# A change to a kernel

A Trainium2 kernel in raw Bass. Each change is traced through the code before it is run; then its result is given, and at the end why.

## The inputs

From the reference program:

~~~python
D_MODEL = 1024
BATCH = 1
SEQ = 256
DEPTH = 1
GRID_W = 64
CTX_LEN = 256
EPS = 1e-6
ROPE_THETA = 10000.0
Q_BLOCK = 128
DIFF_HEADS = 4
DIFF_HEAD_DIM = 64
DIFF_V_DIM = 2 * DIFF_HEAD_DIM
DIFF_WIDTH = DIFF_HEADS * DIFF_V_DIM
DIFF_SCALE = DIFF_HEAD_DIM ** -0.5
MLA_HEADS = 4
MLA_NOPE = 128
MLA_ROPE = 64
MLA_V = 128
MLA_Q_RANK = 256
MLA_KV_RANK = 128
MLA_WIDTH = MLA_HEADS * MLA_V
MLA_SCALE = (MLA_NOPE + MLA_ROPE) ** -0.5
MIX_WIDTH = DIFF_WIDTH + MLA_WIDTH
ROPE_PAIRS = DIFF_HEAD_DIM // 4
IN_SPLITS = (DIFF_HEADS * 2 * DIFF_HEAD_DIM,
             DIFF_HEADS * 2 * DIFF_HEAD_DIM,
             DIFF_HEADS * DIFF_V_DIM,
             MLA_Q_RANK,
             MLA_KV_RANK,
             MLA_ROPE)
IN_COLS = sum(IN_SPLITS)
N_EXPERTS = 32
TOP_K = 4
D_FF = 1024
SWIGLU_LIMIT = 7.0
SWIGLU_ALPHA = 1.702
MOE_BLOCK = 128
POOL_WINDOWS = (2, 4, 8, 16)
POOL_GROUP = D_MODEL // 8
POOL_WIDTH = len(POOL_WINDOWS) * POOL_GROUP
DIL_HEADS_PER_GROUP = 4
S5_CH = 16
def setup_inputs(seed=0):
    out = dict(first_inputs(seed))
    for name, value in second_inputs(seed + 1).items():
        if name != "x":
            out[name + "_2"] = value
    return out
def setup_inputs(seed=0):
    import zlib
    import numpy as np
    out = dict(_drawn_inputs(seed))
    spreads = {}
    factors = {'attn_norm_w': 3.099,
     'q_norm_w': 8.0,
     'kv_norm_w': 8.0,
     'lambda_q1': 3.338,
     'lambda_q2': 200.0,
     'lambda_k2': 3.135,
     'subln_w': 3.532,
     'router_b': 10.663,
     'b1': 8.0,
     'b2': 8.0,
     'attn_norm_g_2': 4.152,
     'pool_scale_2': 6.681,
     's5_a_re_2': 64.0,
     's5_a_im_2': 31.4,
     's5_log_dt_2': 33.096,
     's5_b_re_2': 43.752,
     's5_b_im_2': 44.896,
     's5_c_re_2': 44.16,
     's5_c_im_2': 43.416,
     'ffn_norm_g_2': 13.331,
     'final_norm_g_2': 22.829,
     'rel_bias_2': 3.505}
    for name, (base, spread) in spreads.items():
        noise = np.random.default_rng([zlib.crc32(name.encode()), seed]).standard_normal(out[name].shape)
        drawn = base * np.exp(spread * noise) if base else spread * noise
        out[name] = jnp.asarray(drawn.astype(out[name].dtype))
    for name, factor in factors.items():
        out[name] = (out[name] * factor).astype(out[name].dtype)
    return out
~~~

## The kernel

This version passes the check below. Parts that the changes do not touch are left out, as marked.

~~~python
from contextlib import ExitStack
import concourse.bass as bass
from concourse import mybir
ALU = mybir.AluOpType
ACT = mybir.ActivationFunctionType
F32 = mybir.dt.float32
AX_X = mybir.AxisListType.X
EPS = 1e-6
NS = 8
NX = 7
N1 = 4
SLOT = 2048
WHOLE = [(0, 1), (2, 3), (4, 5), (6, 7), (NS + 6, NS + 5), (NS + 4, NS + 3), (NS + 2, NS + 1), (NS + NX, NS + NX + 1), (NS + NX + 2, NS + NX + 3)]
NE = 32
S = 128
# ... lines 16 to 19 left out
    at = 0
# ... lines 21 to 33 left out
        one = Waits(self.eng)
        one.seen = dict(self.seen)
        return one
    def wait_ge(self, sem, value):
        if value > self.seen.get(id(sem), 0):
            self.eng.wait_ge(sem, value)
            self.seen[id(sem)] = value
# ... lines 41 to 43 left out
    def count(self, ins):
        ins.then_inc(self.sem, 1)
        self.n += 1
        return self.n
    def wait(self):
        self.waits.wait_ge(self.sem, self.n)
class Group:
    def __init__(self, bank, n, room, use):
        self.bank, self.n, self.room, self.use = bank, n, room, use
class Load:
    def __init__(self, slot, fill, after, src, m, n, rank=None, added=0, part=None):
        self.added, self.part, self.slots = added, part, None
        self.slot, self.fill, self.after, self.src, self.m, self.n, self.rank = slot, fill, after, src, m, n, rank
# ... lines 57 to 63 left out
        self.banks, self.at = list(banks), -1
# ... lines 65 to 67 left out
    def group(self, key, bank=None, moved=True, parts=1):
        bank = self.next_bank() if bank is None else bank
        self.n += parts
        room = self.uses[bank]
        self.uses[bank] += 1 if moved else 0
        self.groups[key] = Group(bank, self.n, room, self.uses[bank])
        return bank
# ... lines 75 to 87 left out
    def weight(self, key, src, n, per=4, homes=None):
# ... lines 89 to 95 left out
        first = slots[0]
        self.fills[first] = self.fills.get(first, 0) + 1
        after = max(self.spent_at.get(i, 0) for i in slots)
# ... lines 99 to 111 left out
        for one in self.weights[key][1]:
# ... lines 113 to 117 left out
        old = self.homes[k:] + self.homes[:k]
        self.homes, self.turn, self.held = old[:len(old) - fresh] + self.held + old[len(old) - fresh:], 0, []
    def spent(self, key):
        for one in self.weights[key][1]:
            self.spent_at[one.slot] = self.n
def build(nc, I, out):
    ctx = ExitStack()
    with ctx:
# ... lines 126 to 136 left out
        AR = 30280
        TOP = AR - 2048
        arena = sb("arena", AR)
        PS = ctx.enter_context(nc.psum_tensor("PS", [128, 4096], F32))
# ... lines 141 to 149 left out
        at = [0, 0]
# ... lines 151 to 179 left out
        ident = C("ident")
        xv = xT[:, :].rearrange("p (k t) -> p k t", k=8)
        pe_done = sem("pe_done")
        moved = [sem(f"bank_moved{i}") for i in range(8)]
# ... lines 184 to 198 left out
        plan = Plan(range(NS))
        plan.rotate(range(8))
        G, T, RMS = plan.groups, plan.ticks, {}
        def psum(key, a=0, b=512):
            g = G[key].bank * 512
            return PS[:, g + a:g + b]
        def rms_plan(key, K, n, bank=None):
# ... lines 206 to 294 left out
        sums = {}
# ... lines 296 to 325 left out
        ROPE_FROM = {"dq": (128, 0, 256), "dk": (128, 256, 512), "kr": (64, 256, 512), "qr": (64, 0, 256)}
        ROTS_PRE = {"score": [0, 1, 2, 3], "turn": [4], "value": [5], "mcol": [6]}
        pre_turns = {k: -1 for k in ROTS_PRE}
        ROPES, PBUF = [s[1:] for s in PRE if s[0] == "rope"], []
# ... lines 330 to 412 left out
        TURNS = [s for s in PRE if s[0] == "turn"]
# ... lines 414 to 439 left out
            def room(g):
                w.wait_ge(moved[g.bank], g.room)
# ... lines 442 to 1030 left out
        at[0] = KEPT_TOP
# ... lines 1032 to 1062 left out
        plan.homes = [(4, 5), (6, 7)] + [(NS + i, NS + i - 1) for i in (6, 4, 2)] + [(NS, NS + NX + N1)]
        plan.held = [(0, 1), (2, 3)]
        plan.turn = 0
# ... lines 1066 to 1120 left out
        def plan_experts(x, p, steps):
            p.rotate(range(4, 8))
            for s in steps:
# ... lines 1124 to 1151 left out
                elif kind == "down":
                    for k in range(0, 8, 2):
                        if k % 4 == 0 and not (fixed and k == 0):
                            at = slice(k * 128, k * 128 + 512)
# ... lines 1156 to 1193 left out
        more = Plan([])
        more.homes = WHOLE[:7] + [(NS, NS + NX + N1)]
# ... lines 1196 to 1198 left out
        MORE.pe_done, MORE.moved, MORE.slot_in = sem("pe_done_more"), [sem(f"bank_moved_more{i}") for i in range(8)], {i: sem(f"slot_in_more{i}") for i in sorted({one.slot for one in more.loads})}
        EXPERTS.pe_done, EXPERTS.moved, EXPERTS.slot_in = pe_done, moved, slot_in
        def tensor_route(pe, w):
            def room(g):
                w.wait_ge(moved[g.bank], g.room)
# ... lines 1204 to 1218 left out
        def tensor_experts(pe, w, x, steps):
# ... lines 1220 to 1223 left out
            def room(g):
                w.wait_ge(x.moved[g.bank], g.room)
# ... lines 1226 to 1231 left out
            for s in steps:
                kind = s[0]
                if kind == "gather":
# ... lines 1235 to 1239 left out
                    for c in range(2):
                        room(g_of["gx", i, c])
                        for j in range(4):
                            for t in range(2):
                                f = (2 * c + j // 2) * 256
                                of = hm[t][:, f:f + 256].rearrange("t (p a) -> t a p", a=2)
                                m = pe.matmul(bank(("gx", i, c), j * S, (j + 1) * S), of[:, j % 2, :], sel[:, t, :], start=t == 0, stop=t == 1, skip_group_check=True)
                        m.then_inc(x.pe_done, 1)
                elif kind == "gates":
                    i = s[1]
                    r0, lanes, first, width = x.units[i]
# ... lines 1251 to 1257 left out
                elif kind == "up":
                    _, i, k = s
                    r0, lanes, first, width = x.units[i]
                    rows = [slice(n * width, (n + 1) * width) for n in range(lanes)]
# ... lines 1262 to 1281 left out
                elif kind == "down":
                    i = s[1]
                    r0, lanes, first, width = x.units[i]
                    rows = [slice(n * width, (n + 1) * width) for n in range(lanes)]
# ... lines 1286 to 1307 left out
                elif kind == "flip":
                    i = s[1]
                    for c in range(2):
                        w.wait_ge(x.acted, 2 * i + c + 1)
                        room(g_of["flip", i, c])
                        for j in range(4):
                            of = um[c].rearrange("t (p a) -> t a p", a=4)
# ... lines 1315 to 1370 left out
        def scalar_experts(act, w, own, x, steps):
# ... lines 1372 to 1375 left out
            for s in steps:
# ... lines 1377 to 1414 left out
                elif kind == "b2":
                    for c in range(4):
                        g = g_of["b2", c]
                        w.wait_ge(pe_done, g.n)
                        act.activation(yacc[:, 2 * c:2 * c + 2, :], bank(("b2", c)).rearrange("p (a b) -> p a b", a=2), ACT.Copy).then_inc(moved[g.bank], 1)
# ... lines 1420 to 1483 left out
        def vector_experts(dve, w, own, x, steps):
# ... lines 1485 to 1488 left out
            for s in steps:
                kind = s[0]
                if kind == "pick":
                    i = s[1]
                    r0, lanes, first, width = x.units[i]
# ... lines 1494 to 1497 left out
                    for t in range(2):
                        io = iota1[:, first:first + width].unsqueeze(1).to_broadcast([128, lanes, width])
                        of = at_of[:, t, r0:r0 + lanes].unsqueeze(2).to_broadcast([128, lanes, width])
# ... lines 1501 to 1505 left out
                elif kind == "gates":
                    i = s[1]
                    r0, lanes, first, width = x.units[i]
# ... lines 1509 to 1516 left out
                    for n in range(lanes):
                        rows = slice(n * width, (n + 1) * width)
# ... lines 1519 to 1579 left out
                    own.count(dve.scalar_tensor_tensor(out=krow[0:32, :], in0=bank(("count",), 0, 32)[0:32, :], scalar=32.0, in1=keyrow[0:32, :], op0=ALU.mult, op1=ALU.add))
                    own.count(dve.tensor_scalar(kcol[0:32, :], bank(("count",), 32, 33)[0:32, :], 32.0, keycol[0:32, :], ALU.mult, ALU.add))
                    dve.tensor_copy(ccol[0:32, :], bank(("count",), 32, 33)[0:32, :]).then_inc(moved[g.bank], 1)
# ... lines 1583 to 1623 left out
        def load_all(sp, w, loads, done, filled):
            known = {}
            for one in loads:
# ... lines 1627 to 1639 left out
                rows = src.rearrange("e (p j) n -> p e (j n)", p=128)[:, :, a:a + one.m * SLOT]
                sp.dma_start(slot_view(one.slot, one.m).unsqueeze(1), rows).then_inc(filled[one.slot], 16)
# ... lines 1642 to 1651 left out
        by_use = sorted(range(NS), key=lambda i: plan.spent_at[i])
        plan.slots, gate_slots, plan.turn = by_use[0:6], by_use[6:], 0
        at[0] = 0
# ... lines 1655 to 1661 stand in the diff
        ysT, ysb, ydl, ypl = take(4, 256), take(4, 256), take(2, 256), take(4, 256)
        Ct, St = take(4, 256), take(4, 256)
        bt, cc = take(2, 512), take(2, 512)
# ... lines 1665 to 1670 stand in the diff
        gst = [slot_view(i).rearrange("p (k t) -> p k t", k=8) for i in gate_slots]
        ct = scr[:, 0:1024].rearrange("p (a b) -> p a b", a=2)
        ctmp = scr[:, 1024:1536]
        hr, xr, xi, tm = [scr[:, i * 512:(i + 1) * 512].rearrange("p (a b) -> p a b", a=2) for i in range(4)]
        g1 = scr[:, 0:1024].rearrange("p (a b) -> p a b", a=4)
        sgl = [scr[:, 1024:1280], scr[:, 1280:1536]]
        dmx, dden = [sm() for _ in range(8)], [sm() for _ in range(8)]
        at[0] = 0
# ... lines 1679 to 1688 left out
        s5_in, tab_in, T_in = sem("s5_factors_in"), sem("tab_in"), [sem(f"T_in{i}") for i in range(2)]
        stick_z, stick_s, stick_e, stick_w = sem("stick_z"), sem("stick_s"), sem("stick_e"), sem("stick_w")
        dil_max, dil_exp, dil_p = sem("dil_max"), sem("dil_exp"), sem("dil_p")
# ... lines 1692 to 1696 left out
        x2_square, ff_root, out_square = sem("x2_square"), sem("ff_root"), sem("out_square")
# ... lines 1698 to 1703 stand in the diff
        def projV_steps(name, c0, n):
            for j in range(0, n, 512):
                for t in range(2):
                    yield [("projV", name, c0, n, j, t)]
        def gate_steps(bi):
            for f in range(8):
                yield [("gate", bi, f)]
        def filler_steps():
            yield from projT_steps("lq", 512, 6)
            yield from projT_steps("lk", 1280, 6)
            yield from projV_steps("lv", 2048, 768)
            yield from projT_steps("pu", 0, 4)
            first = [("poolmix",)]
            for one in gate_steps(2):
                yield first + one
                first = []
            yield from gate_steps(1)
            first = [("poolprod",)]
            for f in range(8):
                yield first + [("branch", 0, f)]
                first = []
        def attention_steps():
            for a in (0, 2):
# ... lines 1727 to 1740 stand in the diff
            for q in range(4):
                for hp in range(2):
                    yield left + [("s5body", q, hp)]
                    left = [("s5out", q, hp)]
                left.append(("s5y", q))
            yield left + [("gelu",)]
# ... lines 1747 to 1751 left out
        for one in projT_steps("sq", 2816, 4):
            POST += one
        put(rec)
        for one in projT_steps("sk", 3328, 4):
# ... lines 1756 to 1758 left out
        for n, one in enumerate(projV_steps("sv", 3840, 512)):
# ... lines 1760 to 1762 left out
        for n, one in enumerate(filler_steps()):
# ... lines 1764 to 1769 left out
        for one in att:
            POST += one
        POST += [("kept", 0, j) for j in range(0, 8, 2)]
        POST += [("glu", f) for f in range(4)]
        POST += [("kept", 1, j) for j in range(0, 8, 2)]
        POST += [("branch", 3, f) for f in range(8)]
        POST += [("x2", 0)]
        for f in range(1, 8):
# ... lines 1778 to 1784 stand in the diff
            turn_of[name] += 1
            return ROTS[name][turn_of[name] % len(ROTS[name])]
# ... lines 1787 to 1793 left out
        for s in POST:
# ... lines 1795 to 1806 left out
            elif kind == "projT":
                _, name, c0, tiles, j = s
# ... lines 1809 to 1815 left out
            elif kind == "projV":
                _, name, c0, n, j, t = s
# ... lines 1818 to 1853 left out
            elif kind == "poolprod":
                plan.weight("pool_w", I["pool_w"], 128)
                for i in range(0, 4, 2):
                    both = from_rot("b")
                    plan.group(("poolp", i), both)
                    plan.group(("poolp", i + 1), both)
                    G["poolp", i + 1].room = G["poolp", i].room
# ... lines 1861 to 1876 stand in the diff
                    s5_bank = from_rot("o")
                for j in range(2):
                    plan.group(s + (j,), from_rot("b"))
# ... lines 1880 to 1902 left out
        plan.slots = oldest[0:2] + gate_slots + oldest[2:]
        plan.turn = 0
# ... lines 1905 to 1931 left out
        plan.group(("outfactor",))
# ... lines 1933 to 1948 stand in the diff
            return 2 * q + hp + 1
        def tensor_post(pe, w):
            def tile(key, k, a, b):
                per, mine = plan.weights[key]
                one = mine[k // per]
# ... lines 1954 to 1956 left out
            def room(g):
                w.wait_ge(moved[g.bank], g.room)
# ... lines 1959 to 1977 left out
            for s in POST:
# ... lines 1979 to 2004 left out
                elif kind == "projT":
                    _, name, c0, tiles, j = s
# ... lines 2007 to 2013 left out
                elif kind == "projV":
                    _, name, c0, n, j, t = s
# ... lines 2016 to 2042 left out
                elif kind == "kept":
                    _, i_, f = s
# ... lines 2045 to 2052 stand in the diff
                            one = G["stick", h, 2]
                            w.wait_ge(moved[one.bank], one.use)
                    room(G[s])
                    for q in range(2):
                        a = (f + q) % 4 * 128
                        for k in range(K):
                            i = pe.matmul(psum(s, q * 256, (q + 1) * 256), tile(("wkept", i_, f // 4), k, a, a + 128), yt[:, k, :], start=k == 0, stop=k == K - 1, skip_group_check=True)
# ... lines 2060 to 2063 left out
                        room(G["poolp", n])
                        pe.matmul(psum(("poolp", n), n % 2 * 256, n % 2 * 256 + 256), tile("pool_w", n, 0, 128), ypl[:, n, :], start=True, stop=True, skip_group_check=True).then_inc(pe_done, 1)
# ... lines 2066 to 2072 stand in the diff
                        room(G[s])
                        pe.matmul(psum(s, 0, 256), sbk[:, h, 0:128], sbq[:, h, :], start=True, stop=True, skip_group_check=True)
                        pe.matmul(psum(s, 256, 384), sbk[:, h, 128:256], sbq[:, h, 128:256], start=True, stop=True, skip_group_check=True).then_inc(pe_done, 1)
                    elif i_ == 1:
# ... lines 2077 to 2079 left out
                        pe.matmul(psum(s, 128, 256), ones, st[:, 256:384], start=False, stop=True, skip_group_check=True)
                        pe.matmul(psum(s, 256, 384), C("tri"), st[:, 256:384], start=True, stop=True, skip_group_check=True).then_inc(pe_done, 1)
                    else:
                        w.wait_ge(stick_w, h + 1)
                        for t in range(2):
                            w.wait_ge(moved[G["sv", 0, t].bank], G["sv", 0, t].use)
# ... lines 2086 to 2147 stand in the diff
                    a = f % 2 * 128
# ... lines 2149 to 2213 left out
        def scalar_post(act, w, own):
            def norm_squares(key, tiles, to):
# ... lines 2216 to 2221 left out
                act.activation(to, psum(("rms", key), 0, 256), ACT.Sqrt, scale=1.0 / 1024, bias=eps).then_inc(moved[g.bank], 1)
            w.wait_ge(pe_done, MAIN_N)
            for k in range(8):
                one = EXPERTS.plan.groups["y", LAST, k // 2]
                w.wait_ge(moved[one.bank], one.use)
                act.activation(xw[:, k, :], xv[:, k, :], ACT.Copy, scale=fin_attn[:, k:k + 1]).then_inc(fin_ready, 1)
            for k in range(8):
                act.activation(sqx[k], xv[:, k, :], ACT.Square).then_inc(fin_square, 1)
            for s in POST:
# ... lines 2231 to 2236 left out
                elif kind == "spread":
                    w.wait_ge(pe_done, g.n)
                    act.activation(rows2, psum(s).rearrange("p (a b) -> p a b", a=2), ACT.Copy).then_inc(moved[g.bank], 1)
                elif kind == "projT":
                    _, name, c0, tiles, j = s
                    w.wait_ge(pe_done, g.n)
                    act.activation(proj_dest(name)[:, j:j + 2, :], psum(s).rearrange("p (a b) -> p a b", a=2), ACT.Copy).then_inc(moved[g.bank], 1)
                elif kind == "projV":
                    _, name, c0, n, j, t = s
                    m = min(512, n - j)
                    w.wait_ge(pe_done, g.n)
                    act.activation(proj_dest(name)[:, t, j:j + m], psum(s, 0, m), ACT.Copy).then_inc(moved[g.bank], 1)
# ... lines 2249 to 2252 left out
                elif kind == "branch":
                    n = T["branch", s[1:]]
                    w.wait_ge(pe_done, g.n)
                    if n > 3:
                        old = BRANCHES[n - 4]
                        if old[1] == 0:
                            w.wait_ge(moved[G[old].bank], G[old].use)
                        else:
                            w.wait_ge(mg_ready, T["mg", old[1:]])
# ... lines 2262 to 2269 stand in the diff
                        if i >= 2:
                            w.wait_ge(stick_w, h - 1)
                        act.activation(z, psum(s, 0, 384), ACT.Copy, scale=128 ** -0.5).then_inc(moved[g.bank], 1)
                        w.wait_ge(moved[g.bank], g.use)
                        own.count(act.activation(e_, z, ACT.Abs))
                        own.wait()
                        own.count(act.activation(e_, e_, ACT.Exp, scale=-1.0))
                        own.wait()
# ... lines 2278 to 2300 stand in the diff
                        w.wait_ge(pe_done, G["poolp", n | 1].n)
                        act.activation(ypl[:, n, :], psum(("poolp", n), n % 2 * 256, n % 2 * 256 + 256), ACT.Copy, scale=Pm("pscale", n)).then_inc(moved[one.bank], 1)
# ... lines 2303 to 2313 left out
                elif kind == "x2":
# ... lines 2315 to 2321 left out
                    act.activation(hw[:, f, :], xv[:, f, :], ACT.Copy, scale=Pm("ffn2_w", f)).then_inc(hw_ready, 1)
            g = G["x2norm",]
            w.wait_ge(pe_done, g.n)
            act.activation(ff_r[0], psum(("x2norm",), 0, 2), ACT.Sqrt, scale=1.0 / 1024, bias=eps).then_inc(moved[g.bank], 1)
            g = G["x2factor",]
            w.wait_ge(pe_done, g.n)
            act.activation(rff, psum(("x2factor",), 0, 256), ACT.Copy).then_inc(moved[g.bank], 1)
# ... lines 2329 to 2341 left out
            for i in range(4):
                w.wait_ge(moved[G["acc", i].bank], G["acc", i].use)
                act.activation(sqf[i].rearrange("p (a b) -> p a b", a=2), xv[:, 2 * i:2 * i + 2, :], ACT.Square).then_inc(out_square, 1)
                for k in range(max(2 * i, 5), 2 * i + 2):
                    w.wait_ge(out_square, i + 1)
                    act.activation(xv[:, k, :], xv[:, k, :], ACT.Copy, scale=Pm("fin2_w", k)).then_inc(out_scaled, 1)
            g = G["outnorm",]
            w.wait_ge(pe_done, g.n)
            act.activation(ff_r[1], psum(("outnorm",), 0, 2), ACT.Sqrt, scale=1.0 / 1024, bias=eps).then_inc(moved[g.bank], 1)
            g = G["outfactor",]
            w.wait_ge(pe_done, g.n)
            act.activation(rff, psum(("outfactor",), 0, 256), ACT.Copy).then_inc(moved[g.bank], 1)
        def vector_post(dve, w, own):
# ... lines 2355 to 2363 left out
            for s in POST:
                kind = s[0]
                g = G.get(s)
                if kind == "norm":
# ... lines 2368 to 2377 left out
                    for n in range(4):
                        dve.tensor_scalar(fin_d[n], ident, fin_r[:, n:n + 1], None, ALU.mult).then_inc(fin_root, 1)
# ... lines 2380 to 2412 left out
                elif kind == "kept":
                    _, i_, f = s
# ... lines 2415 to 2425 left out
                    merged.wait()
# ... lines 2427 to 2441 stand in the diff
                    elif i_ == 1:
                        w.wait_ge(pe_done, g.n)
                        dve.tensor_tensor(z, z, psum(s, 0, 384), ALU.subtract).then_inc(moved[g.bank], 1)
                        w.wait_ge(moved[g.bank], g.use)
                        dve.tensor_tensor(z, z, C("mneg"), ALU.add).then_inc(stick_e, 1)
# ... lines 2447 to 2484 stand in the diff
                    def v32(v):
# ... lines 2486 to 2488 left out
                    own.count(dve.tensor_tensor(v32(cc[:, 0, :]), v32(ct[:, 0, :]), b32(cfr), ALU.mult))
# ... lines 2490 to 2499 left out
                elif kind == "s5body":
                    _, q, hp = s
# ... lines 2502 to 2534 left out
                    dve.tensor_tensor(xr, xr, tm, ALU.add).then_inc(s5_h, 1)
# ... lines 2536 to 2556 left out
            def factor(n, key):
# ... lines 2558 to 2564 left out
                dve.tensor_scalar(ffd[0], ident, ff_r[n][:, 0:1], None, ALU.mult).then_inc(ff_root, 1)
                dve.tensor_scalar(ffd[1], ident, ff_r[n][:, 1:2], None, ALU.mult).then_inc(ff_root, 2)
# ... lines 2567 to 2606 left out
        def pool_post(pool, w, own):
            experts_done(w)
            w.wait_ge(skew_out, 16)
            for s in POST:
# ... lines 2611 to 2619 left out
                elif s[0] == "s5body" and s[2] and s[1] < 3:
# ... lines 2621 to 2623 left out
                    for v, x in enumerate((Ct, St)):
                        pool.dma_start(x, tabs[q + 1, v].rearrange("p (a b) -> p a b", a=4)).then_inc(tab_in, 16)
                elif s[0] == "bias_of":
# ... lines 2627 to 2634 stand in the diff
                        pool.dma_start(Tr[hs % 2][:, a, :], rows.rearrange("(p n) -> p n", n=383)[:, 0:256]).then_inc(T_in[hs % 2], 16)
# ... lines 2636 to 2664 left out
        slot_in.update((i, sem(f"slot_in{i}")) for i in sorted({one.slot for one in plan.loads}))
# ... lines 2666 to 2684 left out
        def vector(dve):
# ... lines 2686 to 2691 left out
            with dve.If(dve.value_load(most[0:1, 0:1], min_val=0, max_val=512) > S):
                inside = Waits(dve)
                first_done(inside)
                mine = Order(inside, dve_own_more)
                mine.count(dve.memset(yacc, 0.0))
                mine.wait()
# ... lines 2698 to 2732 left out
        def sync(sp):
# ... lines 2734 to 2746 left out
            for i, (mine, more_of) in enumerate(((2, 0), (4, 0), (5, 1), (5, 3))):
                w.wait_ge(out_ready, mine)
# ... lines 2749 to 2797 left out
    for g, (win, dil) in enumerate(((128, 1), (512, 4), (2048, 16))):
# ... lines 2799 to 2848 left out
~~~

## The check

Each version is built for the chip and then run in the instruction-level simulator with its race detector on. The run must end, and the outputs must be finite and agree with the reference within bounds. A version can fail by a data race, a semaphore race, a deadlock, NaN or inf, wrong values, a read of memory that it has not written, or a refusal by the build. The simulator fills memory that was never written with NaN and refuses most reads of bytes that still belong to an earlier tile.

## Change 1, to the kernel above

~~~diff
--- before.py
+++ after.py
@@ -1655,7 +1655,9 @@
         rows2 = take(2, 256)
         xn = take(8, 256)
         us = take(4, 256)
+        sb_at = at[0]
         sbq, sbk, sbv = take(4, 256), take(4, 256), take(2, 512)
+        dil_more = arena[:, sb_at:sb_at + 3072]
         dlq, dlk, dlv = take(6, 256), take(6, 256), take(2, 768)
         pu = take(4, 256)
         Tr = [take(3, 256) for _ in range(2)]
@@ -1665,6 +1667,8 @@
         scr = take(2048)
         wide = [take(768) for _ in range(2)]
         turned = [take(768) for _ in range(2)]
+        dil_x = wide + [dil_more[:, i * 768:(i + 1) * 768] for i in range(2)]
+        dil_t = turned + [dil_more[:, i * 768:(i + 1) * 768] for i in (2, 3)]
         mgf = take(2048)
         mg = mgf.rearrange("p (k t) -> p k t", k=8)
         gs = [take(256) for _ in range(3)]
@@ -1698,6 +1702,9 @@
         out_pair, out_scaled, out_ready, out_more = sem("out_pair"), sem("out_scaled"), sem("out_ready"), sem("out_more")
         hw_ready, hn_ready, post_root = sem("hw_ready"), sem("hn_ready"), sem("post_root")
         POST = []
+        DUOS = [(p, t) for p in range(2) for t in range(2)]
+        DILS = [(2 * p + q, t) for p, t in DUOS for q in range(2)]
+        SHARES = [[(q, g, g * 128) for g in range(3)] for q in range(2)], [[(q, g, g * 256) for g in range(2)] for q in range(2)] + [[(q, 2, q * 256) for q in range(2)]]
         def projT_steps(name, c0, tiles):
             for j in range(0, tiles, 2):
                 yield [("projT", name, c0, tiles, j)]
@@ -1727,14 +1734,24 @@
                 for i in range(3):
                     for h in (a, a + 1):
                         yield [("stick", h, i)]
-            first = []
-            for hs in range(4):
-                if hs in (1, 2):
-                    first.append(("bias_of", hs + 1))
-                for i in range(3):
-                    for t in range(2):
-                        yield first + [("dil", hs, t, i)]
-                        first = []
+            turns = {u: [[("dturn", 2 * u[0] + q, u[1])] for q in range(2)] for u in DUOS}
+            a, b, c, d = DUOS
+            yield [("dscore",) + a]
+            yield []
+            yield [("dscore",) + b]
+            yield from turns[a]
+            yield [("dval",) + a]
+            yield [("bias_of", 2), ("bias_of", 3)] + turns[b][0]
+            yield turns[b][1]
+            yield [("dscore",) + c]
+            yield [("dval",) + b]
+            yield []
+            yield from turns[c]
+            yield [("dscore",) + d]
+            yield [("dval",) + c]
+            yield []
+            yield from turns[d]
+            yield [("dval",) + d]
         def recurrence_steps():
             yield [("s5init",), ("bias_of", 0), ("bias_of", 1)]
             left = []
@@ -1778,7 +1795,6 @@
             POST += [("x2", f), ("x2sum", f - 1)]
         KEPT = {0: (2, 768, 4), 1: (1, 512, 2)}
         BRANCH = {0: (0, 4), 3: (1280, 4)}
-        PARTS = [(0, 3)], [(0, 2), (2, 3)]
         ROTS = {"f": [0, 1], "a": [2, 3, 4], "b": [5, 6], "o": [7]}
         turn_of = {k: -1 for k in ROTS}
         def from_rot(name):
@@ -1861,16 +1877,14 @@
                 plan.spent("pool_w")
             elif kind == "stick":
                 plan.group(s, from_rot("a"))
-            elif kind == "dil":
-                _, hs, t, i = s
-                if i == 0:
-                    for a, _ in PARTS[t]:
-                        plan.group(s + (a,), from_rot("a"))
-                elif i == 1:
-                    for a in range(0, 3 * (t + 1), 3):
-                        plan.group(s + (a,), from_rot("a"))
-                else:
-                    plan.group(s, from_rot("a"))
+            elif kind == "dscore":
+                for n in range(len(SHARES[s[2]])):
+                    plan.group(s + (n,), from_rot("a"))
+            elif kind == "dturn":
+                for a in range(0, 3 * (s[2] + 1), 3):
+                    plan.group(s + (a,), from_rot("a"))
+            elif kind == "dval":
+                plan.group(s, from_rot("a"))
             elif kind == "s5body":
                 _, q, hp = s
                 if hp == 0:
@@ -1933,16 +1947,7 @@
         xw = mg
         fin_d = [gs[n // 2][:, n % 2 * 128:n % 2 * 128 + 128] for n in range(4)]
         sqx = [(wide + turned)[k // 3][:, k % 3 * 256:k % 3 * 256 + 256] for k in range(8)]
-        wide_of, kinds = {}, [s for s in POST if s[0] in ("stick", "dil") and s[-1] == 0]
-        for i, s in enumerate(kinds):
-            wide_of[s[:-1]] = i
-        turned_of = {}
-        for s in POST:
-            if (s[0] == "stick" and s[-1] == 0) or (s[0] == "dil" and s[-1] == 1):
-                turned_of[s[:-1]] = len(turned_of)
-        AT_WIDE, AT_TURNED = list(wide_of), list(turned_of)
         BRANCHES = [s for s in POST if s[0] == "branch"]
-        DILS = [s[1:3] for s in POST if s[0] == "dil" and s[-1] == 0]
         def proj_dest(name):
             return {"us": us, "sq": sbq, "sk": sbk, "lq": dlq, "lk": dlk, "pu": pu, "sv": sbv, "lv": dlv}[name]
         def s5_key(q, hp):
@@ -2045,8 +2050,8 @@
                     K = KEPT[i_][2]
                     yt = ydl if i_ else ysb
                     if i_:
-                        for hs, t in DILS:
-                            one = G["dil", hs, t, 2]
+                        for u in DUOS:
+                            one = G[("dval",) + u]
                             w.wait_ge(moved[one.bank], one.use)
                     else:
                         for h in range(4):
@@ -2066,7 +2071,7 @@
                 elif kind == "stick":
                     _, h, i_ = s
                     hc = slice(h * 128, h * 128 + 128)
-                    st = turned[turned_of["stick", h] % 2]
+                    st = turned[h % 2]
                     if i_ == 0:
                         for name in ("sq", "sk"):
                             w.wait_ge(moved[G[name, h].bank], G[name, h].use)
@@ -2086,62 +2091,69 @@
                         room(G[s])
                         pe.matmul(psum(s, 0, 256), sbv[:, 0, hc], st[:, 0:256], start=True, stop=False, skip_group_check=True)
                         pe.matmul(psum(s, 128, 256), sbv[:, 1, hc], st[:, 256:384], start=False, stop=True, skip_group_check=True).then_inc(pe_done, 1)
-                elif kind == "dil":
-                    _, hs, t, i_ = s
-                    rows = slice((hs % 2) * 64, (hs % 2) * 64 + 64)
-                    nk, nb = 128 * (t + 1), 3 * (t + 1)
-                    unit = ("dil", hs, t)
-                    x = wide[wide_of[unit] % 2]
-                    if i_ == 0:
-                        for a, e in PARTS[t]:
-                            room(G[s + (a,)])
-                            for g in range(a, e):
-                                h = g * 4 + hs
-                                for name in ("lq", "lk"):
-                                    w.wait_ge(moved[G[name, h // 2].bank], G[name, h // 2].use)
-                                i = pe.matmul(psum(s + (a,), (g - a) * nk, (g - a + 1) * nk), dlq[rows, h // 2, t * 128:(t + 1) * 128], dlk[rows, h // 2, 0:nk], start=True, stop=True, skip_group_check=True)
-                            i.then_inc(pe_done, 1)
-                    elif i_ == 1:
-                        w.wait_ge(dil_p, DILS.index((hs, t)) + 1)
+                elif kind == "dscore":
+                    _, p, t = s
+                    nk = 128 * (t + 1)
+                    for name in ("lq", "lk"):
+                        for g in range(3):
+                            w.wait_ge(moved[G[name, 2 * g + p].bank], G[name, 2 * g + p].use)
+                    for n in range(len(SHARES[t])):
+                        room(G[s + (n,)])
+                    for g in range(3):
+                        for q in range(2):
+                            n, c = [(n, c) for n, share in enumerate(SHARES[t]) for q_, g_, c in share if (q_, g_) == (q, g)][0]
+                            rows = slice(q * 64, q * 64 + 64)
+                            i = pe.matmul(psum(s + (n,), c, c + nk), dlq[rows, 2 * g + p, t * 128:(t + 1) * 128], dlk[rows, 2 * g + p, 0:nk], start=True, stop=True, skip_group_check=True)
+                            if (q, g, c) == SHARES[t][n][-1]:
+                                i.then_inc(pe_done, 1)
+                elif kind == "dturn":
+                    _, hs, t = s
+                    n = DILS.index((hs, t))
+                    w.wait_ge(dil_p, n + 1)
+                    for a in range(0, 3 * (t + 1), 3):
+                        room(G[s + (a,)])
+                        for b in range(3):
+                            i = pe.transpose(psum(s + (a,), b * 128, (b + 1) * 128), dil_x[n % 4][:, (a + b) * 128:(a + b + 1) * 128], ident)
+                        i.then_inc(pe_done, 1)
+                elif kind == "dval":
+                    _, p, t = s
+                    nb = 3 * (t + 1)
+                    for q in range(2):
                         for a in range(0, nb, 3):
-                            room(G[s + (a,)])
-                            for b in range(3):
-                                i = pe.transpose(psum(s + (a,), b * 128, (b + 1) * 128), x[:, (a + b) * 128:(a + b + 1) * 128], ident)
-                            i.then_inc(pe_done, 1)
-                    else:
-                        pt = turned[turned_of[unit] % 2]
-                        for a in range(0, nb, 3):
-                            one = G[unit + (1, a)]
+                            one = G["dturn", 2 * p + q, t, a]
                             w.wait_ge(moved[one.bank], one.use)
-                        for j in (0, 512):
-                            for n in range(2):
-                                w.wait_ge(moved[G["lv", j, n].bank], G["lv", j, n].use)
-                        room(G[s])
-                        for b in range(nb):
-                            g, kb = b // (t + 1), b % (t + 1)
-                            h = g * 4 + hs
-                            i = pe.matmul(psum(s, 0, 128)[rows, :], dlv[:, kb, h * 64:(h + 1) * 64], pt[:, b * 128:(b + 1) * 128], start=b == 0, stop=b == nb - 1, skip_group_check=True)
-                        i.then_inc(pe_done, 1)
+                    for j in (0, 512):
+                        for n in range(2):
+                            w.wait_ge(moved[G["lv", j, n].bank], G["lv", j, n].use)
+                    room(G[s])
+                    for b in range(nb):
+                        g, kb = b // (t + 1), b % (t + 1)
+                        for q in range(2):
+                            h = g * 4 + 2 * p + q
+                            pt = dil_t[DILS.index((2 * p + q, t)) % 4]
+                            i = pe.matmul(psum(s, 0, 128)[q * 64:q * 64 + 64, :], dlv[:, kb, h * 64:(h + 1) * 64], pt[:, b * 128:(b + 1) * 128], start=b == 0, stop=b == nb - 1, skip_group_check=True)
+                    i.then_inc(pe_done, 1)
                 elif kind == "s5body":
                     _, q, hp = s
                     w.wait_ge(s5_in, 64)
                     w.wait_ge(moved[G["us", q].bank], G["us", q].use)
                     for j in range(2):
-                        n = hp * 2 + j
                         room(G[s + (j,)])
-                        for v in range(2):
+                    for v in range(2):
+                        for j in range(2):
+                            n = hp * 2 + j
                             i = pe.matmul(psum(s + (j,), v * 256, (v + 1) * 256), bt[32 * n:32 * n + 32, v, q * 128:(q + 1) * 128], us[32 * n:32 * n + 32, q, :], start=True, stop=True, skip_group_check=True)
-                        i.then_inc(pe_done, 1)
+                            if v:
+                                i.then_inc(pe_done, 1)
                 elif kind == "s5out":
                     _, q, hp = s
                     w.wait_ge(s5_h, s5_key(q, hp))
                     room(G[s])
-                    for j in range(2):
-                        n = hp * 2 + j
-                        o = psum(s, 0, 256)[32 * n:32 * n + 32, :]
-                        c = slice((q * 4 + n) * 32, (q * 4 + n) * 32 + 32)
-                        pe.matmul(o, cc[:, 0, c], hr[:, j, :], start=True, stop=False, skip_group_check=True)
-                        i = pe.matmul(o, cc[:, 1, c], xr[:, j, :], start=False, stop=True, skip_group_check=True)
+                    for v, of in enumerate((hr, xr)):
+                        for j in range(2):
+                            n = hp * 2 + j
+                            c = slice((q * 4 + n) * 32, (q * 4 + n) * 32 + 32)
+                            i = pe.matmul(psum(s, 0, 256)[32 * n:32 * n + 32, :], cc[:, v, c], of[:, j, :], start=v == 0, stop=v == 1, skip_group_check=True)
                     i.then_inc(pe_done, 1)
                 elif kind == "glu":
                     f = s[1]
@@ -2262,8 +2274,7 @@
                     act.activation(gs[(n - 1) % 3], psum(s, 0, 256), ACT.Sigmoid).then_inc(gate_s, 1)
                 elif kind == "stick":
                     _, h, i_ = s
-                    unit = ("stick", h)
-                    i = wide_of[unit]
+                    i = h
                     z, e_ = wide[i % 2][:, 0:384], wide[i % 2][:, 384:768]
                     if i_ == 0:
                         w.wait_ge(pe_done, g.n)
@@ -2278,23 +2289,28 @@
                         act.activation(e_, e_, ACT.Ln, bias=1.0).then_inc(stick_z, 1)
                     elif i_ == 1:
                         w.wait_ge(stick_e, h + 1)
-                        act.activation(turned[turned_of[unit] % 2][:, 0:384], z, ACT.Exp).then_inc(stick_w, 1)
-                elif kind == "dil":
-                    _, hs, t, i_ = s
+                        act.activation(turned[h % 2][:, 0:384], z, ACT.Exp).then_inc(stick_w, 1)
+                elif kind == "dscore":
+                    _, p, t = s
+                    for q in range(2):
+                        n = DILS.index((2 * p + q, t))
+                        w.wait_ge(dil_max, n + 1)
+                        xx = dil_x[n % 4][:, 0:384 * (t + 1)]
+                        act.activation(xx, xx, ACT.Exp, bias=dmx[n], accum_out=dden[n]).then_inc(dil_exp, 1)
+                elif kind == "dturn":
+                    _, hs, t = s
                     n = DILS.index((hs, t))
-                    unit = ("dil", hs, t)
-                    if i_ == 0:
-                        w.wait_ge(dil_max, n + 1)
-                        xx = wide[wide_of[unit] % 2][:, 0:384 * (t + 1)]
-                        act.activation(xx, xx, ACT.Exp, bias=dmx[n], accum_out=dden[n]).then_inc(dil_exp, 1)
-                    elif i_ == 1:
-                        i = turned_of[unit]
-                        old = AT_TURNED[i - 2]
-                        for a in range(0, 3 * (t + 1), 3):
-                            one = G[s + (a,)]
-                            w.wait_ge(pe_done, one.n)
-                            w.wait_ge(pe_done, G[old + (2,)].n)
-                            act.activation(turned[i % 2][:, a * 128:(a + 3) * 128], psum(s + (a,), 0, 384), ACT.Copy).then_inc(moved[one.bank], 1)
+                    if n < 2:
+                        w.wait_ge(pe_done, G["stick", 2 + n, 2].n)
+                    elif n < 4:
+                        w.wait_ge(pe_done, G["stick", 3, 2].n)
+                    else:
+                        old = DILS[n - 4]
+                        w.wait_ge(pe_done, G["dval", old[0] // 2, old[1]].n)
+                    for a in range(0, 3 * (t + 1), 3):
+                        one = G[s + (a,)]
+                        w.wait_ge(pe_done, one.n)
+                        act.activation(dil_t[n % 4][:, a * 128:(a + 3) * 128], psum(s + (a,), 0, 384), ACT.Copy).then_inc(moved[one.bank], 1)
                 elif kind == "poolprod":
                     for n in range(4):
                         one = G["poolp", n]
@@ -2427,15 +2443,13 @@
                     merged.count(dve.tensor_tensor(mg[:, f:f + 2, :], mg[:, f:f + 2, :], gk, ALU.add))
                 elif kind == "stick":
                     _, h, i_ = s
-                    unit = ("stick", h)
-                    i = turned_of[unit]
-                    z, e_ = wide[wide_of[unit] % 2][:, 0:384], wide[wide_of[unit] % 2][:, 384:768]
-                    st = turned[i % 2][:, 0:384]
+                    z, e_ = wide[h % 2][:, 0:384], wide[h % 2][:, 384:768]
+                    st = turned[h % 2][:, 0:384]
                     if i_ == 0:
                         w.wait_ge(rest_in, 16)
                         w.wait_ge(stick_z, h + 1)
-                        if i >= 2:
-                            w.wait_ge(pe_done, G[AT_TURNED[i - 2] + (2,)].n)
+                        if h >= 2:
+                            w.wait_ge(pe_done, G["stick", h - 2, 2].n)
                         own.count(dve.scalar_tensor_tensor(out=st, in0=z, scalar=0.0, in1=e_, op0=ALU.max, op1=ALU.add))
                         own.wait()
                         dve.tensor_tensor(st, st, C("m01"), ALU.mult).then_inc(stick_s, 1)
@@ -2447,38 +2461,46 @@
                     else:
                         w.wait_ge(pe_done, g.n)
                         dve.tensor_copy(ysb[:, h, :], psum(s, 0, 256)).then_inc(moved[g.bank], 1)
-                elif kind == "dil":
-                    _, hs, t, i_ = s
-                    unit = ("dil", hs, t)
-                    n, nk = DILS.index((hs, t)), 128 * (t + 1)
-                    i = wide_of[unit]
-                    x = wide[i % 2]
-                    if i_ == 0:
-                        old = AT_WIDE[i - 2]
-                        if old[0] == "stick":
-                            w.wait_ge(stick_w, old[1] + 1)
-                        else:
-                            w.wait_ge(pe_done, G[old + (1, 3 * old[2])].n)
-                        w.wait_ge(T_in[hs % 2], 48 * (hs // 2 + 1))
-                        for a, e in PARTS[t]:
-                            one = G[s + (a,)]
-                            w.wait_ge(pe_done, one.n)
-                            dve.scalar_tensor_tensor(out=x[:, a * nk:e * nk].rearrange("p (g n) -> p g n", n=nk), in0=psum(s + (a,), 0, (e - a) * nk).rearrange("p (g n) -> p g n", n=nk), scalar=0.125,
-                                                     in1=Tr[hs % 2][:, a:e, 256 - nk:256], op0=ALU.mult, op1=ALU.add).then_inc(moved[one.bank], 1)
-                        for a, _ in PARTS[t]:
-                            w.wait_ge(moved[G[s + (a,)].bank], G[s + (a,)].use)
-                        xx = x[:, 0:3 * nk]
-                        own.count(dve.tensor_reduce(dmx[n], xx, AX_X, ALU.max))
-                        own.wait()
-                        dve.tensor_scalar(dmx[n], dmx[n], -1.0, None, ALU.mult).then_inc(dil_max, 1)
+                elif kind == "dscore":
+                    _, p, t = s
+                    nk, n0 = 128 * (t + 1), DILS.index((2 * p, t))
+                    if n0 == 0:
+                        w.wait_ge(stick_w, 4)
+                    elif n0 == 2:
+                        w.wait_ge(pe_done, G["stick", 3, 2].n)
+                    else:
+                        old = DILS[n0 - 3]
+                        w.wait_ge(pe_done, G["dturn", old[0], old[1], 3 * old[1]].n)
+                    for q in range(2):
+                        w.wait_ge(T_in[q], 48 * (p + 1))
+                    for n, share in enumerate(SHARES[t]):
+                        one = G[s + (n,)]
+                        w.wait_ge(pe_done, one.n)
+                        for q in sorted({q for q, g, c in share}):
+                            mine = [(g, c) for q_, g, c in share if q_ == q]
+                            (g0, c0), m = mine[0], len(mine)
+                            i = dve.scalar_tensor_tensor(out=dil_x[(n0 + q) % 4][:, g0 * nk:(g0 + m) * nk].rearrange("p (g n) -> p g n", n=nk), in0=psum(s + (n,), c0, c0 + m * nk).rearrange("p (g n) -> p g n", n=nk), scalar=0.125,
+                                                         in1=Tr[q][:, g0:g0 + m, 256 - nk:256], op0=ALU.mult, op1=ALU.add)
+                            if q == share[-1][0]:
+                                i.then_inc(moved[one.bank], 1)
+                            else:
+                                own.count(i)
+                    own.wait()
+                    for n in range(len(SHARES[t])):
+                        w.wait_ge(moved[G[s + (n,)].bank], G[s + (n,)].use)
+                    for q in range(2):
+                        dve.tensor_reduce(dmx[n0 + q], dil_x[(n0 + q) % 4][:, 0:3 * nk], AX_X, ALU.max, negate=True).then_inc(dil_max, 1)
+                    for q in range(2):
+                        n = n0 + q
+                        xx = dil_x[n % 4][:, 0:3 * nk]
                         w.wait_ge(dil_exp, n + 1)
                         own.count(dve.reciprocal(dden[n], dden[n]))
                         own.wait()
                         dve.tensor_scalar(xx, xx, dden[n], None, ALU.mult).then_inc(dil_p, 1)
-                    elif i_ == 2:
-                        rows = slice((hs % 2) * 64, (hs % 2) * 64 + 64)
-                        w.wait_ge(pe_done, g.n)
-                        dve.tensor_copy(ydl[rows, hs // 2, t * 128:(t + 1) * 128], psum(s, 0, 128)[rows, :]).then_inc(moved[g.bank], 1)
+                elif kind == "dval":
+                    _, p, t = s
+                    w.wait_ge(pe_done, g.n)
+                    dve.tensor_copy(ydl[:, p, t * 128:(t + 1) * 128], psum(s, 0, 128)).then_inc(moved[g.bank], 1)
                 elif kind == "s5init":
                     def b32(v):
                         return v.unsqueeze(2).to_broadcast([128, 16, 32])
@@ -2627,8 +2649,8 @@
                     hs = s[1]
                     if hs >= 2:
                         for t in range(2):
-                            for a, _ in PARTS[t]:
-                                one = G["dil", hs - 2, t, 0, a]
+                            for n in range(len(SHARES[t])):
+                                one = G["dscore", 0, t, n]
                                 w.wait_ge(moved[one.bank], one.use)
                     for a in range(3):
                         rows = skew[a * 4 + hs, :, :].rearrange("p n -> (p n)")[127:127 + 128 * 383]
~~~

### Trace

1. Hunks in order.
 - Allocation: `sb_at`; `dil_more` aliases `sbq, sbk, sbv`. `dil_x` is `wide` plus two slices, `dil_t` is `turned` plus two.
 - Tables: `DUOS`, `DILS`, `SHARES`.
 - Steps: `dil` becomes `dscore`, `dturn`, `dval`; `bias_of` 2 and 3 move.
 - `PARTS`, `wide_of`, `turned_of`, `AT_WIDE`, `AT_TURNED` go.
 - Plan: groups from rotation "a", banks 2, 3, 4.
 - Tensor: `kept` waits, `stick` index, three new kinds, and reordered loops in `s5body` and `s5out`.
 - Scalar: exp per head, turned copies.
 - Vector: scores, max with `negate=True`, probabilities, a full-height `dval` copy.
 - Pool: `bias_of` waits on `("dscore", 0, t, n)`.

2. Sizes. `sbq`, `sbk` and `sbv` are 1024 columns each, 3072 together, and four slices of 768 fill exactly that. `dil_x[2]` and `dil_x[3]` take columns 0 to 1536; `dil_t[2]` and `dil_t[3]` take 1536 to 3072. No new space is used. The body of `take` is left out.

3. Indices. `DUOS` is (0,0), (0,1), (1,0), (1,1). `DILS` is (0,0), (1,0), (0,1), (1,1), (2,0), (3,0), (2,1), (3,1). So n0 is 0, 2, 4, 6 in the order in which the `dscore` steps come, and each running semaphore count n + 1 follows that order. A score tile index `2 * g + p` equals the earlier `h // 2` for h = 4g + 2p + q.

4. Are the aliased stick operands dead when overwritten? The vector engine at n0 = 2 does `w.wait_ge(pe_done, G["stick", 3, 2].n)`. All matmuls reading `sbq`, `sbk`, `sbv` precede that count, and matmuls complete in program order by the Trainium skill's TensorE page. The scalar copy for n = 2, 3 carries the same wait. The scalar writers of those operands are ordered before the PE reads by `moved` waits. Closed.

5. `dil_x[0]` and `dil_x[1]`: n0 = 0 waits `stick_w` for 4, and the Exp that raises it is the last reader of `wide`. At n0 = 4, `DILS[1]` is (1,0), so the wait is on `G["dturn", 1, 0, 0]`, after both transposes of units 0 and 1. At n0 = 6, `DILS[3]` is (1,1), so the wait is on `G["dturn", 1, 1, 3]`, the last group of that unit. Closed by `3 * old[1]`.

6. `dil_t`: n = 0 waits stick 2, n = 1 waits stick 3, matching `turned[h % 2]`. For n = 4 to 7 the wait is `G["dval", old[0] // 2, old[1]]`, the reader of unit n - 4. Closed.

7. Does `pe_done` rise in planned order within a `dscore`? With g outer and q inner, t = 0 ends share 0 at (g 2, q 0) and share 1 at (g 2, q 1). With t = 1, share 0 ends at (1, 0), share 1 at (1, 1), share 2 at (2, 1). The order is 0, 1, 2, as `plan.group` counted. In `s5body` both increments sit in v = 1, j = 0 then j = 1, again as planned.

8. Vector side. For share 2 of t = 1, q = 0 is counted on `own` and q = 1 raises `moved`. Is q = 0's PSUM read finished when `moved` fires? VectorE is a strict FIFO by the Trainium skill, q = 1 follows q = 0, and the reduction additionally has `own.wait()` and the `moved` waits. The addresses are `c0 = q * 256`, m = 1, `Tr[q][:, 2:3, 0:256]`, matching the matmul columns. The negated maximum feeds `bias=dmx[n]`, and the reciprocal waits for `dil_exp`. The `negate` operand is an argument whose builder definition is not printed.

9. `T_in`: each `bias_of` issues three DMAs of 16, so 48 per load. p = 0 waits 48 and p = 1 waits 96. The second loads wait for every score group of p = 0, so neither count can be met by mixed loads. Closed.

10. Could the streams deadlock? PE, scalar, vector and pool walk the same `POST`. `dscore` b needs three "a" banks; `dscore` a is drained by the vector engine without needing anything from b. Vector waits for `dil_exp` are met in the same scalar step. `dscore` c sits before `dval` b on PE, scalar and vector alike. Its Tr loads come after `dval` a in pool's stream and depend only on p = 0 scores. Transpose groups are drained by scalar, whose waits point only backward. The merging helper for the steps, empty lists included, is left out; `lq`, `lk`, `lv` fillers come first and the att start index stays 12.

11. `dval`: two groups are open in one bank, on partitions 0–63 and 64–127. These are different quadrants, and `first_mm` clears only the quadrants written. Both heads use K = 128, so they differ in column tile only, which the skill's PSUM page allows in one bank. The copy to `ydl[:, p, ...]` matches rows q * 64. `s5out` likewise uses 32-partition column tiles. Closed.

12. Row tiles. `s5body` alternates 32-row tiles, but j selects both tile and bank, so each bank sees one row tile. Closed by `psum(s + (j,), ...)`. In `dscore`, `rows = slice(q * 64, q * 64 + 64)` makes q = 0 and q = 1 different row tiles. With t = 0, `SHARES[0]` gives each q its own bank. With t = 1, shares 0 and 1 do too, but the third is `[(q, 2, q * 256) for q in range(2)]`: q = 0 to columns 0–255 and q = 1 to columns 256–511 of one bank.

13. Is anything between those two writes? At g = 2 the loop issues q = 0 then q = 1 with no wait; all `room` calls come before the loop, and the only `then_inc` for share 2 is on q = 1. Both matmuls write all 128 partitions, N = 256. The skill's PSUM page says that different row tiles cannot access one bank at the same time, that software must order them, and that such fp32 writes of 4 or more columns raise `PSUM_COLLISION`. Program-order completion does not help, since row tiles overlap in flight. Disjoint columns do not help either, since the conflict is per bank and quadrant. The removed code processed one `hs` per unit, so a bank's fills were all from one row tile and the next fill waited in `room`.

14. Weighing. Buffer reuse, counts and values hold on the printed lines. The riskiest alias, `dil_x[2]` over `sbq`, is closed by the stick 3 wait. What remains is the third share at `("dscore", 0, 1)` and again at `("dscore", 1, 1)`: two adjacent matmuls from different row tiles into one bank with nothing ordering them. That is present on every schedule. Whether the simulator's detector covers two writes by the same engine is the uncertainty. The forecast is a PSUM bank conflict, reported as a race at the first t = 1 score step.

Verdict before the run: it fails with a data race (chance of passing: 44 in 100).

### Result

The version failed with a data race.

~~~text
PsumBankConflict: PSUM bank conflict (core 0): PE WRITE(PS) and the earlier PE WRITE(PS) both use PSUM bank 3, partitions 0-31, and nothing orders them: the earlier instruction is PE instruction #3118 and engine PE is only synchronized with PE instructions through #3089. PSUM collision: two Tensor Engine matmuls from different row tiles (stationary operands at SBUF partitions 0 and 64, tiling mode 64x128) write the same PSUM bank quadrant (partitions 0-127 and 0-127) without ordering. The PE array runs different row tiles of one tiling mode concurrently; on trn2 this is NRT error 1004 (PSUM_COLLISION) at 4 or more fp32 columns per matmul and silently wrong sums at 1-2 columns.
Prior Instruction I-4049 :  PE Matmult out=[dt.float32@PS_set+1536:[[4096, 128], [1, 256]]] in=[dt.float32@arena_set+9216:[[30280, 64], [1, 256]], dt.float32@arena_set+7808:[[30280, 64], [1, 128]]] start_tensor_calc=True stop_tensor_calc=True tile_size=(64, 128) tile_position=(0, 0) 
Current Instruction I-4050 :  PE Matmult out=[dt.float32@PS_set+1792:[[4096, 128], [1, 256]]] in=[dt.float32@arena_set+1947136:[[30280, 64], [1, 256]], dt.float32@arena_set+1945728:[[30280, 64], [1, 128]]] start_tensor_calc=True stop_tensor_calc=True tile_size=(64, 128) tile_position=(64, 0)  update:S[pe_done]++1
~~~

## Trying a fix

Steps 12 to 14 found it. Bank 3 is the third share of `("dscore", 0, 1)`: I-4049 is q = 0 at `PS` offset 1536 from SBUF partition 0, I-4050 is q = 1 at 1792 from partition 64. A completion wait must separate them, at `("dscore", 1, 1)` too.

~~~diff
--- before.py
+++ after.py
@@ -1880,5 +1880,5 @@
             elif kind == "dscore":
                 for n in range(len(SHARES[s[2]])):
-                    plan.group(s + (n,), from_rot("a"))
+                    plan.group(s + (n,), from_rot("a"), parts=2 if n == 2 else 1)
             elif kind == "dturn":
                 for a in range(0, 3 * (s[2] + 1), 3):
@@ -2104,6 +2104,8 @@
                             n, c = [(n, c) for n, share in enumerate(SHARES[t]) for q_, g_, c in share if (q_, g_) == (q, g)][0]
                             rows = slice(q * 64, q * 64 + 64)
+                            if n == 2 and q:
+                                w.wait_ge(pe_done, G[s + (n,)].n - 1)
                             i = pe.matmul(psum(s + (n,), c, c + nk), dlq[rows, 2 * g + p, t * 128:(t + 1) * 128], dlk[rows, 2 * g + p, 0:nk], start=True, stop=True, skip_group_check=True)
-                            if (q, g, c) == SHARES[t][n][-1]:
+                            if n == 2 or (q, g, c) == SHARES[t][n][-1]:
                                 i.then_inc(pe_done, 1)
                 elif kind == "dturn":
~~~

The q = 0 matmul of share 2 now raises `pe_done` itself, and q = 1 waits for that count. `parts=2` reserves both increments, so the group's final count still means both halves are written and later counts shift together. Only n = 2 is touched, which exists only at t = 1, and no bank is added. The wait needs only PE's own earlier work, so it cannot deadlock. The remaining risk is a hidden fault in the aliases or left-out merging code. Chance of passing: 84 in 100.

The patched version passed the check.

The run confirms that a `pe_done` wait between the two halves satisfies the check, at both t = 1 units; the patched version was not run on a chip. It cures the fault: q = 1 starts only after q = 0 has completed. It gives up their overlap at g = 2. "A completion wait must separate them" is too strong: banks not shared between the heads, as at t = 0, would also remove the conflict. At t = 1 each head has 768 columns and so needs two banks, four in all, while rotation "a" holds three. With every `room` call before the first matmul, a fourth group from rotation "a" would wait for a bank that this same step has yet to fill, so that cure also needs a fourth bank, in this rotation or from another, or a later `room` call.

## Why change 1 failed

The rule comes from the message and the Trainium skill's PSUM page: matmuls from different row tiles may not write one PSUM bank at once, and software must order them. A chip would be harmed: at 256 fp32 columns the page gives error 1004. The old kernel was protected because each `dil` unit used one `hs`, hence one row tile, and the next unit's matmuls into the same bank waited in `room`.

The trace in hindsight. The forecast was right, by the true cause; steps 12 and 13 decided it. The message confirms the missing order and settles step 14's doubt whether the detector covers two writes by one engine.

The recount of `DILS`, of the 3072 columns, of the waits at n0 = 4 and 6, and of 48 and 96 agrees with the code.

Step 10's "the att start index stays 12" and the merging of empty steps rest on left-out lines, and step 8 left `negate` open. The patched version keeps these parts and passed, so the simulator accepts them; step 8's completion order on VectorE remains an inference for the chip.

To carry over. When a change packs several heads' matmuls into one PSUM bank, list each one's stationary start partition: different row tiles of one tiling mode that write the same bank quadrant need different banks, or a wait or an explicit drain between them, and disjoint columns do not help. Then count the banks claimed before the first matmul against the rotation's length.
